# A change to a kernel

A Trainium2 kernel in Tile for eight cores. Each change is traced through the code before it is run; then its result is given, and at the end why.

## The inputs

From the reference program:

~~~python
D_MODEL = 1024
BATCH = 1
SEQ = 512
DEPTH = 1
CTX_LEN = 256
GRID_W = 64
H_A = 8
DK_A = 128
DV_A = 128
W_A = H_A * DV_A
QKV_A = 2 * H_A * DK_A + W_A
CONV_W = 5
H_B = 4
DQK_B = 128
DV_B = 256
W_B = H_B * DV_B
CHUNK = 64
EPS = 1e-6
COL_NAMES = ('a_q', 'a_k', 'a_v', 'a_z', 'a_beta', 'a_alpha',
             'b_q', 'b_k', 'b_v', 'b_o', 'b_z', 'b_i', 'b_f',
             'g_a', 'g_b')
COL_SIZES = (H_A * DK_A, H_A * DK_A, W_A, W_A, 2 * H_A, 2 * H_A,
             H_B * DQK_B, H_B * DQK_B, W_B, W_B, W_B, 2 * H_B, 2 * H_B,
             D_MODEL, D_MODEL)
COL_OFFSETS = tuple(int(o) for o in np.cumsum(COL_SIZES)[:-1])
N_COLS = int(sum(COL_SIZES))
kernel_name = 'hybrid_deltanet_mlstm_prefix_dit'
_drawn_inputs = setup_float32
def setup_float32(seed: int = 0) -> dict:
    key = jax.random.key(0)
    ks = jax.random.split(key, 20)
    f32 = jnp.float32
    def nrm(k, shape, s):
        return jax.random.normal(k, shape, f32) * s
    x = nrm(ks[0], (BATCH, SEQ, D_MODEL), 1.0)
    c = nrm(ks[1], (BATCH, D_MODEL), 1.0)
    ctx = nrm(ks[2], (BATCH, CTX_LEN, D_MODEL), 1.0)
    c_ctx = nrm(ks[3], (D_MODEL,), 1.0)
    ada_w = nrm(ks[4], (DEPTH, D_MODEL, 3 * D_MODEL), 0.5 * D_MODEL ** -0.5)
    ada_b = nrm(ks[5], (DEPTH, 3 * D_MODEL), 0.02)
    norm_g = 1.0 + nrm(ks[6], (DEPTH, D_MODEL), 0.02)
    w_in = nrm(ks[7], (DEPTH, D_MODEL, N_COLS), D_MODEL ** -0.5)
    conv_w = nrm(ks[8], (DEPTH, CONV_W, QKV_A), CONV_W ** -0.5)
    a_log = jnp.log(jax.random.uniform(ks[9], (DEPTH, 2, H_A), f32, 1.0, 16.0))
    dt = jnp.exp(jax.random.uniform(ks[10], (DEPTH, 2, H_A), f32,
                                    math.log(1e-3), math.log(1e-1)))
    dt_bias = dt + jnp.log(-jnp.expm1(-dt))
    norm_a_g = 1.0 + nrm(ks[11], (DEPTH, DV_A), 0.02)
    i_bias = nrm(ks[12], (DEPTH, 2, H_B), 0.1)
    f_bias = jnp.linspace(3.0, 6.0, H_B, dtype=f32) + nrm(ks[13], (DEPTH, 2, H_B), 0.1)
    norm_b_g = 1.0 + nrm(ks[14], (DEPTH, DV_B), 0.02)
    w_pa = nrm(ks[15], (DEPTH, W_A, D_MODEL), W_A ** -0.5)
    w_pb = nrm(ks[16], (DEPTH, W_B, D_MODEL), W_B ** -0.5)
    w_out = nrm(ks[17], (DEPTH, D_MODEL, D_MODEL), D_MODEL ** -0.5)
    final_g = 1.0 + nrm(ks[18], (D_MODEL,), 0.02)
    return {'x': x, 'c': c, 'ctx': ctx, 'c_ctx': c_ctx, 'ada_w': ada_w, 'ada_b': ada_b,
            'norm_g': norm_g, 'w_in': w_in, 'conv_w': conv_w, 'a_log': a_log,
            'dt_bias': dt_bias, 'norm_a_g': norm_a_g, 'i_bias': i_bias, 'f_bias': f_bias,
            'norm_b_g': norm_b_g, 'w_pa': w_pa, 'w_pb': w_pb, 'w_out': w_out,
            'final_g': final_g}
def setup_float32(seed=0):
    import zlib
    import numpy as np
    out = dict(_drawn_inputs(seed))
    spreads = {}
    factors = {'c_ctx': 3.429,
     'ada_b': 4.939,
     'norm_g': 8.0,
     'a_log': 2.745,
     'norm_a_g': 25.98,
     'i_bias': 33.117,
     'norm_b_g': 41.47,
     'final_g': 8.394}
    for name, (base, spread) in spreads.items():
        noise = np.random.default_rng([zlib.crc32(name.encode()), seed]).standard_normal(out[name].shape)
        drawn = base * np.exp(spread * noise) if base else spread * noise
        out[name] = __import__('jax').numpy.asarray(drawn.astype(out[name].dtype))
    for name, factor in factors.items():
        out[name] = (out[name] * factor).astype(out[name].dtype)
    return out
def setup_inputs():
    return {k: jnp.asarray(v).astype(jnp.bfloat16) for k, v in setup_float32(0).items()}
~~~

## The kernel

This version passes the check below. Parts that the changes do not touch are left out, as marked.

~~~python
import numpy as np, ml_dtypes
import concourse.bass as bass
from concourse import mybir
bf = mybir.dt.bfloat16
f32 = mybir.dt.float32
u16 = mybir.dt.uint16
A = mybir.AluOpType
AF = mybir.ActivationFunctionType
P = 128
G = [list(range(8))]
NEG = -1.0e30
EPS = 1e-6
# ... lines 13 to 21 left out
def _consts():
    i = np.arange(P)
    r, c = i[:, None], i[None, :]
    eye = (r == c)
# ... lines 26 to 38 left out
def kernel(tc, ins, outs):
# ... lines 40 to 43 left out
    PE, DV, ACT, PO, SP = nc.tensor, nc.vector, nc.scalar, nc.gpsimd, nc.sync
    def mm(out, lhsT, rhs, start=True, stop=True):
        return PE.matmul(out, lhsT=lhsT, rhs=rhs, start=start, stop=stop)
    def after(inst, earlier, sync=False):
        cls = mybir.DependencyClass.Sync if sync else mybir.DependencyClass.NoSync
        tc.add_manual_dep(inst.ins, earlier.ins.name, mybir.DependencyInfo(cls, mybir.DependencyReason.DATA), reason="order")
    LNEXP, SILU = "natural_log_exp_and_others", "silu_and_others"
    phases = []
    def phase(name):
        p = ACT.preload_act_table_set(name)
        if phases:
            for i in phases[-1][1]:
                after(p, i)
            after(p, phases[-1][0])
        phases.append((p, []))
    def act(out, in_, fn, **kw):
        i = ACT.activation(out, in_, fn, **kw)
        after(i, phases[-1][0])
# ... lines 62 to 69 stand in the diff
                "late": "late", "Cs": "six0", "Cb": "u0", "kth": "Wbk", "ktl": "Wbq",
# ... lines 71 to 77 stand in the diff
            return pjp.tile(list(shape), dt, name=nm, tag="pj")
        def pf(shape=(P, 512), dt=f32, nm="pf"):
            return pfp.tile(list(shape), dt, name=nm, tag="pf")
# ... lines 81 to 84 left out
        CB = S([P, 19, P], bf, "CB")
        CF = S([P, 3, P], f32, "CF")
# ... lines 87 to 132 left out
        ada2 = S([P, 8, P], bf, "ada2")
        gated.append(SP.dma_start(out=ada2[:], in_=adaw[:, :, own(2048)]))
        alg = S([P, 2], bf, "alg"); dtb = S([P, 2], bf, "dtb"); ibb = S([P, 2], bf, "ibb"); fbb = S([P, 2], bf, "fbb")
        nag = S([P, P], bf, "nag"); nbg = S([P, P], bf, "nbg"); fg = S([P, 512], bf, "fg"); xr = S([P, 512], bf, "xr")
        for t, nm in ((alg, "a_log"), (dtb, "dt_bias"), (ibb, "i_bias"), (fbb, "f_bias")):
# ... lines 138 to 143 left out
        def loadbig(name, src):
            wt = S([P, 8, 1024], bf, name)
            for q in range(4):
                gated.append(SP.dma_start(out=wt[:, 2 * q:2 * q + 2], in_=ins[src][0].rearrange("(k p) c -> p k c", p=P)[:, 2 * q:2 * q + 2]))
            return wt
        eye = CB[:, 0]
        U = [CB[:, 1], CB[:, 2]]
        V = [CB[:, 3], CB[:, 4]]
        NG = [CB[:, 5], CB[:, 6]]
        seq = [[0, 1, 2, 3, 4, 5], [1, 0, 5, 4, 3, 2]]
        ones = S([P, P], bf, "ones"); DV.memset(ones[:], 1.0)
        onesf = S([P, P], f32, "onesf"); DV.memset(onesf[:], 1.0)
        epsc = S([P, 1], f32, "epsc"); DV.memset(epsc[:], EPS)
# ... lines 157 to 165 left out
        with tc.collective(replica_groups=G, shared_outs=[ss8[:]], sems=1) as cc:
            (rs,) = cc.sems
            cc.remote_dma_broadcast_einops(ss8[:], ssx[:], remote_sem=rs, repeat="R p f -> S p R f")
            trig0 = cc.last_trigger
            cc.wait_inc(rs, 16, acquire=[ss8[:]])
# ... lines 171 to 187 left out
        def modcol(w, j, out):
            p = pj((P, 4))
            for k in range(8):
                mm(p[:], w[:, k], sc[:, k], k == 0, k == 7)
            DV.tensor_scalar(out, p[:, 0:2], RB[:, 1 + j:2 + j], None, A.add)
            DV.tensor_tensor(out, p[:, 2:4], out, A.add)
# ... lines 194 to 204 left out
        for v, (t0, n) in ((0, (2, 4)), (1, (0, 2))):
            px = pj((P, n * 128))
            for t in range(n):
# ... lines 208 to 210 left out
                mm(px[:, 128 * t:128 * t + 128], xl[:, t0 + t], eye, False, True)
            sl = slice(128 * t0, 128 * (t0 + n))
            act(hm[:, 0, sl], px[:], AF.Identity, bias=shf[:, v:v + 1], scale=sc1[:, v:v + 1])
            DV.scalar_tensor_tensor(uu[:, 0:n * 128], px[:], sc1[:, v:v + 1], hm[:, 0, sl], A.mult, A.subtract)
# ... lines 215 to 221 left out
        for q, dst in ((0, hT), (1, hTl)):
            with tc.collective(replica_groups=G, shared_outs=[dst[:]], sems=1) as cc:
                (rs,) = cc.sems
                cc.remote_dma_broadcast_einops(dst[:], hm[:, q], remote_sem=rs, repeat="R p f -> S p R f")
                trig.append(cc.last_trigger)
                cc.wait_inc(rs, 16, acquire=[dst[:]])
        dg = S([P, 15, P], bf, "dg")
        for j in (5, 6, 7, 8, 9, 10, 11, 12, 13, 14, 0, 1, 2, 3, 4):
            z0 = DV.tensor_scalar(dg[:, j], eye, RB[:, 4 + j:5 + j], None, A.mult)
            after(z0, last_hm)
        kraw = S([P, 776], bf, "kraw"); vraw = S([P, 776], bf, "vraw"); qraw = S([P, 516], bf, "qraw")
        for t, spots in ((kraw, (0, 258, 774)), (vraw, (0, 258, 774)), (qraw, (0, 514))):
# ... lines 234 to 240 stand in the diff
        eyeb = eye.unsqueeze(1).to_broadcast([P, 12, P])
        for l in range(7):
            z0 = DV.tensor_copy((zb[:, l] if l < 6 else Tb[:]).rearrange("p d c f -> p (d c) f"), eyeb)
            after(z0, last_hm)
        Uf = S([P, 2, P], f32, "Uf")
        DV.tensor_copy(Uf[:], CB[:, 1:3])
        warm = pf(nm="warm")
        for _ in range(12):
            mm(warm[:], eye, CB[:, 1:5].rearrange("p a b -> p (a b)"))
# ... lines 250 to 252 left out
        Wpa = loadbig("Wpa", "w_pa")
        DV.tensor_copy(Wz[:, :, 128:132].unsqueeze(3), S1[:].rearrange("p k (a h) -> p k a h", h=8)[:, :, :, bass.ds(vpid, 1)])
# ... lines 255 to 258 left out
        def gproj(w, src, out, evac):
            for k in range(8):
                mm(out, w[:, k], src(k), k == 0, k == 7)
                if k % 2:
                    if k == 7:
                        evac()
                    yield
        def run(g):
            for _ in g:
                pass
        fillers = []
        def fill(n):
            while n > 0 and fillers:
                try:
                    next(fillers[0])
# ... lines 274 to 279 stand in the diff
            p = pool((P, 512), nm=nm)
            yield from gproj(W[nm], lambda k: hT[:, k, ho:ho + n], p[:, 0:n], lambda: DV.tensor_copy(raw[:, ro:ro + n], p[:, 0:n]))
        def gconv(raw, dst, tap, base, do, n, pool=pj):
            p2 = pool((P, 512), nm="cv")
            for j in range(5):
                mm(p2[:, 0:n], dg[:, tap + j], raw[:, base + j:base + j + n], j == 0, j == 4)
                if j == 2:
                    yield
            act(dst[:, do:do + n], p2[:, 0:n], AF.Silu)
            yield
        Gc = S([P, 6, 4], f32, "Gc")
        pg_ = pj((P, 6, 4), nm="pgc")
# ... lines 292 to 295 left out
        run(gin("ak", kraw, 2, 0, 256))
        run(gin("ak", kraw, 262, 256, 512))
        def softplus_parts(y, name):
            ab = S([P, 6, 2], f32, "ab" + name); l1 = S([P, 6, 2], f32, "l1" + name)
            DV.scalar_tensor_tensor(ab[:], y, -1.0, y, A.mult, A.max)
            act(ab[:], ab[:], AF.Exp, scale=-1.0)
            act(l1[:], ab[:], AF.Ln, bias=onesf[:, 0:1])
            return l1
        Ya = S([P, 6, 2], f32, "Ya")
        DV.tensor_tensor(Ya[:], Gc[:, :, 2:4], dtb[:].unsqueeze(1).to_broadcast([P, 6, 2]), A.add)
        l1 = softplus_parts(Ya[:], "a")
        nA = S([P, 2], f32, "nA")
        act(nA[:], alg[:], AF.Exp)
# ... lines 309 to 311 left out
        DV.tensor_tensor(gg[:], gg[:], nA[:].unsqueeze(1).to_broadcast([P, 6, 2]), A.mult)
        ghi = S([P, 6, 2], bf, "ghi"); glo = S([P, 6, 2], bf, "glo")
        DV.tensor_copy(ghi[:], gg[:])
        DV.tensor_tensor(glo[:], gg[:], ghi[:], A.subtract)
        beta = S([P, 6, 2], f32, "beta")
        DV.tensor_scalar(beta[:], Gc[:, :, 0:2], -1.0, 80.0, A.mult, A.min)
        act(beta[:], beta[:], AF.Exp)
        DV.tensor_scalar(beta[:], beta[:], 1.0, None, A.add)
        DV.reciprocal(beta[:], beta[:])
        gvh = S([P, 2, 6, P], bf, "gvh"); gvl = S([P, 2, 6, P], bf, "gvl")
        for d in range(2):
# ... lines 323 to 332 stand in the diff
            for s, lh in enumerate((U[d], V[d], ones[:])):
                o = pn[:, 6 * (2 * s + d):6 * (2 * s + d) + 6]
                mm(o, lh, ghi[:, :, d], True, False)
                mm(o, lh, glo[:, :, d], False, True)
        eg = S([P, 3, 2, 6], f32, "eg")
        act(eg[:].rearrange("p a b c -> p (a b c)"), pn[:, 0:36], AF.Exp)
        E = S([P, 2, 6, P], bf, "E")
        for d in range(2):
            for h in range(2):
                p = pj((P, 3, P), nm="E")
                for i in range(3):
                    mm(p[:, i], U[d], gvh[:, d, 3 * h + i], True, False)
                    mm(p[:, i], U[d], gvl[:, d, 3 * h + i], False, True)
                act(E[:, d, 3 * h:3 * h + 3], p[:], AF.Exp)
        pk = pj((P, 16), nm="pk")
# ... lines 348 to 351 left out
        act(lnr[:, 0:6], pk[:, 0:6], AF.Ln, bias=epsc[:])
        act(rkq[:, 0:6], lnr[:, 0:6], AF.Exp, scale=-0.5)
        act(irk[:], lnr[:, 0:6], AF.Exp, scale=0.5)
        rk = rkq[:, 0:6]
        rkb = rk.unsqueeze(2).to_broadcast([P, 6, 2])
# ... lines 357 to 360 left out
        pkk = [pj((P, 3, P), nm="kk") for _ in range(2)]
        for c in range(6):
            mm(pkk[c // 3][:, c % 3], kc[:, 128 * c:128 * c + 128], kc[:, 128 * c:128 * c + 128])
# ... lines 364 to 385 stand in the diff
        qd = S([P, 2, 512], bf, "qd")
        rq = S([P, 4], f32, "rq")
# ... lines 388 to 392 left out
        def g_if():
            DV.tensor_copy(Wb[:, :, 384:388].unsqueeze(3), S2[:].rearrange("p k (a h) -> p k a h", h=4)[:, :, :, bass.ds(vhead, 1)])
            pif = pf((P, 6, 4), nm="pif")
            for t in range(6):
                for k in range(8):
                    mm(pif[:, t], tokpart(k, t), Wb[:, k, 384:388], k == 0, False)
                for k in range(8):
                    mm(pif[:, t], hTl[:, k, 128 * t:128 * t + 128], Wb[:, k, 384:388], False, k == 7)
                yield
            DV.tensor_copy(Mc[:], pif[:])
            DV.tensor_tensor(Yb[:], Mc[:, :, 2:4], fbb[:].unsqueeze(1).to_broadcast([P, 6, 2]), A.add)
            DV.tensor_tensor(ig[:], Mc[:, :, 0:2], ibb[:].unsqueeze(1).to_broadcast([P, 6, 2]), A.add)
            l1b = softplus_parts(Yb[:], "b")
            DV.scalar_tensor_tensor(lf[:], Yb[:], 0.0, l1b[:], A.min, A.subtract)
            for d in range(2):
                for n in range(1, 6):
                    c, cp = seq[d][n], seq[d][n - 1]
                    DV.tensor_tensor(lfp[:, c, d:d + 1], lfp[:, cp, d:d + 1], lf[:, cp, d:d + 1], A.add)
        def g_kt():
            p = pf((P, 6, P), bf, nm="kt")
            for t in range(6):
                PE.transpose(p[:, t], kc[:, 128 * t:128 * t + 128], eye)
                if t % 3 == 2:
                    if t == 5:
                        DV.tensor_copy(kt[:], p[:])
                        for c in (0, 1, 2, 5, 3, 4):
                            for d in range(2):
                                PO.tensor_scalar(KQ[:, d, c, 0], kt[:, c], ckd[:, c, d:d + 1], None, A.mult)
                        for c in range(6):
                            for d in range(2):
                                if c < 3:
                                    DV.tensor_scalar(KV[:, d, c, 0], kt[:, c], cke[:, c, d:d + 1], None, A.mult)
                                else:
                                    ACT.activation(KV[:, d, c, 0], kt[:, c], AF.Copy, scale=cke[:, c, d:d + 1])
                    yield
        def g_vt():
            p = pf((P, 6, P), bf, nm="vt")
            for t in range(6):
                PE.transpose(p[:, t], vc[:, 128 * t:128 * t + 128], eye)
                if t % 3 == 2:
                    if t == 5:
                        DV.tensor_copy(vt[:], p[:])
                        for c in range(6):
                            for d in range(2):
                                if c in (1, 5):
                                    ACT.activation(KV[:, d, c, 1], vt[:, c], AF.Copy, scale=cvb[:, c, d:d + 1])
                                else:
                                    DV.tensor_scalar(KV[:, d, c, 1], vt[:, c], cvb[:, c, d:d + 1], None, A.mult)
                    yield
        def g_q():
            yield from gin("aq", qraw, 2, 256, 512, pool=pf)
        def g_cq():
            yield from gconv(qraw, qc, 0, 0, 0, 512, pool=pf)
            DV.tensor_tensor(qsq[:], qc[:], qc[:], A.mult)
            for d in range(2):
                DV.tensor_tensor(qd[:, d], qc[:], EB[:, d].rearrange("p a b -> p (a b)"), A.mult)
        def g_kq():
            pq_ = pf((P, 16), nm="pq")
            for t in range(4):
                mm(pq_[:, t:t + 1], qsq[:, 128 * t:128 * t + 128], ones[:, 0:1])
            DV.tensor_copy(rq[:], pq_[:, 0:4])
            p = pf((P, 4, P), nm="kq")
            for i in range(4):
                mm(p[:, i], kc[:, 256 + 128 * i:384 + 128 * i], qc[:, 128 * i:128 * i + 128])
            for i in range(4):
                for d in range(2):
                    DV.scalar_tensor_tensor(KQ[:, d, 2 + i, 1], p[:, i], rk[:, 2 + i:3 + i], ET[:, d, i], A.mult, A.mult)
            yield
        kT = S([P, 768], bf, "kT"); qT = S([P, 512], bf, "qT")
        klo = S([P, 768], bf, "klo"); qlo = S([P, 512], bf, "qlo")
        def g_bqk(wn, hi, lo, o, n):
            p = pf((P, n), nm=wn)
            for q, hh in enumerate((hT, hTl)):
                for k in range(8):
# ... lines 467 to 472 left out
                    if k % 2 or n == 512:
                        if q and k == 7:
                            ACT.copy(hi[:, o:o + n], p[:])
# ... lines 476 to 488 stand in the diff
            pb = pf((P, 2, 6), nm="pb")
            for d in range(2):
                mm(pb[:, d], Uf[:, d], lf[:, :, d], True, False)
# ... lines 492 to 543 stand in the diff
                for i in range(4):
                    act(e[:, d, i], nMd[:, d, i], AF.Exp, bias=aa[:, 2 + i, d:d + 1])
            yield
        inter = ex[:, 8:16].rearrange("p (i d) -> p i d", d=2)
        vb = S([P, 6, P], bf, "vb")
        def g_bv():
            for t in range(6):
                p = pf((P, P), nm="bv")
                for k in range(8):
                    mm(p[:], tokpart(k, t), Wb[:, k, 0:128], k == 0, k == 7)
                    if k == 3:
                        yield
                ACT.copy(vb[:, t], p[:])
                yield
        zs = S([P, 4, P], bf, "zs")
        zb2 = S([P, 4, P], bf, "zb2"); ob = S([P, 4, P], f32, "ob")
        gsend = S([P, 8, 2, 64], bf, "gsend")
        def g_za():
            for t in range(4):
                p = pf((P, P), nm="za")
                for k in range(8):
                    mm(p[:], hT[:, k, 256 + 128 * t:384 + 128 * t], Wz[:, k, 0:128], k == 0, k == 7)
                    if k == 3:
                        yield
                act(zs[:, t], p[:], AF.Silu)
                yield
        def g_oz():
            for t in range(4):
                p = pf((P, 256), nm="boz")
                for k in range(8):
                    mm(p[:], hP[:, k, 128 * t:128 * t + 128], Wb[:, k, 128:384], k == 0, k == 7)
                    if k % 2 and k < 7:
                        yield
                act(ob[:, t], p[:, 0:128], AF.Tanh, scale=0.5)
                act(zb2[:, t], p[:, 128:256], AF.Silu)
                yield
        def g_g():
            for i, nm in enumerate(("ga", "gb")):
                p = pf(nm=nm)
                tg = S([P, 512], f32, "tg%d" % i)
                def evac():
                    act(tg[:], p[:], AF.Tanh, scale=0.5)
                    DV.tensor_scalar(gsend[:, :, i], tg[:].rearrange("p (s t) -> p s t", t=64), 0.5, 0.5, A.mult, A.add)
                for k in range(8):
                    mm(p[:], W[nm][:, k], hT[:, k, 256:768], k == 0, k == 7)
                    if k == 7:
                        evac()
                    yield
        def steps(g, n):
            for _ in range(n):
                try:
                    next(g)
                except StopIteration:
                    return
                yield
        def switch(name):
# ... lines 600 to 612 stand in the diff
            return t.rearrange("p c (n u b) -> p c n u b", u=2, b=b)[:, :, :, par]
        def half1(t, par, b):
            return t.rearrange("p (n u b) -> p n u b", u=2, b=b)[:, :, par]
        def zstep(l, d):
            b = 1 << l
            pz = 1 - d
            z = pj((P, 6, 64), nm="z")
            for c in range(6):
                mm(z[:, c].rearrange("p (n b) -> p n b", b=b), An[:, d, c], half1(eye if l == 0 else TT[:, d, c], pz, b))
            msk = half1(lvm[:, l, d], pz, b).unsqueeze(1).to_broadcast([P, 6, 64 // b, b])
            DV.copy_predicated(half(zb[:, l, d], pz, b), msk, z[:].rearrange("p c (n b) -> p c n b", b=b))
        def tstep(l, d):
# ... lines 625 to 627 left out
            if l:
                pt = pj((P, 6, 64), nm="ptT")
                for c in range(6):
                    mm(pt[:, c].rearrange("p (n b) -> p n b", b=b), Tb[:, d, c], half1(zl[:, c], pz, b))
                ACT.copy(half(TT[:, d], pz, b), pt[:].rearrange("p c (n b) -> p c n b", b=b))
            pq = pj((P, 6, 64), nm="ptN")
            for c in range(6):
# ... lines 635 to 652 stand in the diff
        z7 = S([P, 6, 64], bf, "z7")
        for d in range(2):
# ... lines 655 to 660 stand in the diff
        for d in range(2):
            lo = H[d]
            for c in range(6):
                mm(x7[lo, c], Tb[lo, d, c, lo], z7[lo, c])
        for d in range(2):
            (DV.tensor_copy if d else ACT.copy)(TT[H[d], d, :, H[1 - d]], x7[H[d]])
        fill(3)
        wu = S([P, 2, 6, 2, P], bf, "wu")
        for c in (0, 1, 5, 2, 3, 4):
            p = pj((P, 2, 2, P), nm="wu")
            for d in range(2):
                mm(p[:, d].rearrange("p a b -> p (a b)"), TT[:, d, c], KV[:, d, c].rearrange("p a b -> p (a b)"))
            if c in (1, 2, 4):
                DV.tensor_scalar(wu[:, :, c], p[:], irk[:, c:c + 1], None, A.mult)
            else:
                ACT.activation(wu[:, :, c], p[:], AF.Copy, scale=irk[:, c:c + 1])
            if c in (5, 3):
                fill(1)
        MT = S([P, 2, 6, P], bf, "MT"); Qt = S([P, 2, 6, P], bf, "Qt")
        Sd = S([P, 2, 6, P], bf, "Sd")
        def mq(n):
            p = pj((P, 2, 256), nm="MQ")
            for d in range(2):
                c = seq[d][n]
# ... lines 685 to 690 left out
            for d in range(2):
                c = seq[d][n]
                if n < 5:
                    DV.scalar_tensor_tensor(MT[:, d, c], eye, eg[:, 2, d, c:c + 1], p[:, d, 0:128], A.mult, A.subtract)
            return p
        def qtil(n, p):
            for d in range(2):
                c = seq[d][n]
                DV.tensor_tensor(Qt[:, d, c], qd[:, d, 128 * (c - 2):128 * (c - 2) + 128], p[:, d, 128:256], A.subtract)
        def sstep(n):
            p = pj((P, 2, P), nm="Sd")
            for d in range(2):
                c = seq[d][n]
                mm(p[:, d], KQ[:, d, c, 0], wu[:, d, c, 1], True, n == 0)
                if n > 0:
                    mm(p[:, d], MT[:, d, c], Sd[:, d, n], False, True)
            ACT.copy(Sd[:, :, n + 1], p[:])
        sstep(0)
        m1 = mq(1)
        fill(2)
        sstep(1)
        pm_ = mq(2)
        fill(2)
        qtil(2, pm_)
        for n in range(2, 5):
            sstep(n)
            pm_ = mq(n + 1)
            fill(3)
            qtil(n + 1, pm_)
        fill(2)
        po = pj((P, 4, P), nm="po")
        for i in range(4):
            c = 2 + i
            for d in range(2):
# ... lines 725 to 733 stand in the diff
            mm(p_qk[:, i], kT[:, ks], qT[:, qs], True, False)
            mm(p_qk[:, i], kT[:, ks], qlo[:, qs], False, False)
            mm(p_qk[:, i], klo[:, ks], qT[:, qs], False, True)
        kth = S([P, 6, P], bf, "kth"); ktl = S([P, 6, P], bf, "ktl")
        for src, dst in ((kT, kth), (klo, ktl)):
            p = pj((P, 6, P), bf, nm="kthl")
# ... lines 740 to 745 stand in the diff
        wl = wblk[:, 3072:4096].rearrange("p (d i t) -> p d i t", d=2, t=P)
        VW = [S([P, 5, 130], bf, "VW%d" % d) for d in range(2)]
        for d in range(2):
            w = ex[:, 16 + 5 * d:21 + 5 * d]
            DV.tensor_copy(VW[d][:, :, 128], w)
            DV.tensor_tensor(VW[d][:, :, 129], w, VW[d][:, :, 128], A.subtract)
            for n in range(5):
                if d == 0:
                    DV.tensor_scalar(VW[d][:, n, 0:128], vb[:, seq[d][n]], w[:, n:n + 1], None, A.mult)
                else:
                    ACT.activation(VW[d][:, n, 0:128], vb[:, seq[d][n]], AF.Copy, scale=w[:, n:n + 1])
        for d in range(2):
            DV.tensor_tensor(wf[:, d], p_qk[:], e[:, d], A.mult)
            ACT.copy(wh[:, d], wf[:, d])
        fill(6)
        Cs = S([P, 2, 5, 130], f32, "Cs")
        for n in range(5):
            p = pj((P, 2, 130), nm="Cs")
            for d in range(2):
                c = seq[d][n]
# ... lines 766 to 772 left out
            fill(2)
        Cb = S([P, 2, 4, P], bf, "Cb")
        nn = S([P, 2, 4], f32, "nn"); nhl = S([P, 2, 4, 2], bf, "nhl")
        for d in range(2):
            ACT.copy(Cb[:, d], Cs[:, d, 1:5, 0:128])
        DV.tensor_tensor(nn[:], Cs[:, :, 1:5, 128], Cs[:, :, 1:5, 129], A.add)
        DV.tensor_copy(nhl[:, :, :, 0], nn[:])
        DV.tensor_tensor(nhl[:, :, :, 1], nn[:], nhl[:, :, :, 0], A.subtract)
        for d in range(2):
            DV.tensor_tensor(wl[:, d], wf[:, d], wh[:, d], A.subtract)
# ... lines 783 to 789 stand in the diff
                mm(pa[:, i], qT[:, 128 * i:128 * i + 128], Cb[:, d, n])
            pab.append((pa, pb_))
        pden = pj((P, 2, 2, 4, 2), nm="pden")
        for d in range(2):
            for i in range(4):
                qs = slice(128 * i, 128 * i + 128)
                n = seq[d].index(2 + i) - 2
# ... lines 797 to 804 left out
        DV.tensor_tensor(dn2[:], den[:], em[:].rearrange("p i d -> p d i"), A.max)
        DV.scalar_tensor_tensor(den[:], den[:], -1.0, dn2[:], A.mult, A.max)
# ... lines 807 to 849 stand in the diff
            cc.remote_dma_broadcast_einops(ssall[:], ssb[:], remote_sem=rs, repeat="R p f -> S p R f")
            cc.wait_inc(rs, 16, acquire=[ssall[:]])
        ssp = S([P, 2, 5], f32, "ssp")
        DV.tensor_copy(ssp[:].unsqueeze(1), ssall[:].rearrange("p (h u) f -> p h u f", u=2)[:, bass.ds(vhead, 1)])
        rb = S([P, 4], f32, "rb")
        DV.tensor_tensor(rb[:], ssp[:, 0, 0:4], ssp[:, 1, 0:4], A.add)
        act(rb[:], rb[:], AF.Ln, bias=epsc[:], scale=1.0 / 256)
        act(rb[:], rb[:], AF.Exp, scale=-0.5)
        DV.scalar_tensor_tensor(gzb, ob[:], 1.0, zb2[:], A.add, A.mult)
        nbh = S([P, P], f32, "nbh")
        DV.tensor_scalar(nbh[:], nbg[:], 0.5, None, A.mult)
        DV.tensor_tensor(gzb, gzb, nbh[:].unsqueeze(1).to_broadcast([P, 4, P]), A.mult)
        yb = S([P, 4, P], bf, "yb")
        pyb = pj((P, 4, P), bf)
        for i in range(4):
            DV.scalar_tensor_tensor(yb[:, i], hb[:, i], rb[:, i:i + 1], gzb[:, i], A.mult, A.mult)
# ... lines 866 to 879 stand in the diff
            p = pj((P, 8, 64))
            for n in range(8):
                for k in range(8):
                    mm(p[:, n], w[:, k, 128 * n:128 * n + 128], r[:, k], k == 0, k == 7)
            t = S([P, 8, 64], f32, "yt%d" % i)
            DV.tensor_tensor(t[:], p[:], grecv[:, :, i], A.mult)
# ... lines 886 to 890 left out
        pg = pj()
        for h in range(2):
            for q in range(4):
                mm(pg[64 * h:64 * h + 64, 128 * q:128 * q + 128], gcol[:, 4 * h + q:4 * h + q + 1].to_broadcast([P, 64]), eye)
        gate = S([P, 512], f32, "gate")
        ACT.copy(gate[:], pg[:])
        pout = pj()
        for k in range(8):
            for h in range(2):
                mm(pout[64 * h:64 * h + 64, :], yT[:, k], Wo[:, k, 512 * h:512 * h + 512], k == 0, k == 7)
# ... lines 901 to 906 left out
        pf = pj((P, 1))
# ... lines 908 to 914 left out
        with tc.collective(replica_groups=G, shared_outs=[fall[:]], sems=1) as cc:
            (rs,) = cc.sems
            cc.remote_dma_broadcast_einops(fall[:], fin[:], remote_sem=rs, repeat="R p f -> S p R f")
            cc.wait_inc(rs, 16, acquire=[fall[:]])
# ... lines 919 to 925 left out
~~~

## The check

Each version is built for the chip and then run in the instruction-level simulator with its race detector on. The run must end, and the outputs must be finite and agree with the reference within bounds. A version can fail by a data race, a semaphore race, a deadlock, NaN or inf, wrong values, a read of memory that it has not written, or a refusal by the build. The simulator fills memory that was never written with NaN and refuses most reads of bytes that still belong to an earlier tile. Tile gives a tile its slot at its first write; tiles of one tag take their slots in the order in which the code first writes them, while other ready work may be reordered; a deadlock over slots is found when the kernel is built.

## Change 1, to the kernel above

~~~diff
--- before.py
+++ after.py
@@ -62,8 +62,8 @@
         phases[-1][1].append(i)
         return i
     sb_cm = tc.sbuf_pool(name="sb", bufs=1)
-    pj_cm = tc.psum_pool(name="pj", bufs=6)
-    pf_cm = tc.psum_pool(name="pf", bufs=2)
+    pj_cm = tc.psum_pool(name="pj", bufs=5)
+    pf_cm = tc.psum_pool(name="pf", bufs=3)
     with sb_cm as sb, pj_cm as pjp, pf_cm as pfp, tc.manual_schedule(engines={mybir.EngineType.PE}):
         TAGS = {"hTl": "hl", "wblk": "hl", "zb": "zbwo", "Wpb": "zbwo", "hT": "hw", "Wo": "hw",
                 "ada": "six0", "KV": "six0", "hP": "hpf", "fall": "hpf",
@@ -71,7 +71,7 @@
                 "VW0": "ksq", "VW1": "kraw", "klo": "vraw", "qlo": "qraw",
                 "gvh": "t3a", "MT": "t3a", "gvl": "t3b", "Qt": "t3b", "E": "t3c", "Sd": "t3c", "junk4": "t3c",
                 "kt": "xs", "vt": "xh", "arow": "hm", "Wa3": "six1", "wu": "six1", "uu": "j0", "tg0": "j0", "yb": "j0", "tg1": "j1", "ybs": "j1",
-                "ET": "u0", "EB": "u1", "gz": "u1", "dg": "dgn", "yt1": "eaa", "ob": "eaa", "Uf": "ufn", "nbh": "ufn"}
+                "ET": "u0", "EB": "u1", "oa": "u1", "dg": "dgn", "yt1": "eaa", "ob": "eaa", "Uf": "ufn", "nbh": "ufn"}
         def S(shape, dt, name):
             return sb.tile(shape, dt, name=name, tag=TAGS.get(name, name))
         def pj(shape=(P, 512), dt=f32, nm="pj"):
@@ -234,7 +234,7 @@
             for s in spots:
                 w = 4 if s == 258 else 2
                 DV.memset(t[:, s:s + w], 0.0)
-        acol = S([P, 6, 64], f32, "acol")
+        acol = S([P, 2, 32], f32, "acol")
         DV.memset(acol[:], 0.0)
         zb = S([P, 6, 2, 6, P], bf, "zb")
         Tb = S([P, 2, 6, P], bf, "Tb")
@@ -274,6 +274,13 @@
                     n -= 1
                 except StopIteration:
                     fillers.pop(0)
+        def a2a(src, name):
+            dst = S([P, 8, 64], bf, name)
+            with tc.collective(replica_groups=G, shared_outs=[dst[:]], sems=1) as cc:
+                (rs,) = cc.sems
+                cc.remote_dma_broadcast_einops(dst[:], src, remote_sem=rs, rearrange="R p S f -> S p R f")
+                cc.wait_inc(rs, 16, acquire=[dst[:]])
+            return dst
         kc = S([P, 768], bf, "kc"); vc = S([P, 768], bf, "vc"); qc = S([P, 512], bf, "qc")
         ksq = S([P, 768], bf, "ksq"); qsq = S([P, 512], bf, "qsq")
         def gin(nm, raw, ro, ho, n, pool=pj):
@@ -323,10 +330,11 @@
             for gsrc, gdst in ((ghi, gvh), (glo, gvl)):
                 DV.tensor_tensor(gdst[:, d], V[d].unsqueeze(1).to_broadcast([P, 6, P]), gsrc[:, :, d:d + 1].to_broadcast([P, 6, P]), A.mult)
         phase(SILU)
+        run(gin("av", vraw, 2, 0, 256))
         run(gconv(kraw, kc, 5, 0, 0, 256))
         run(gconv(kraw, kc, 5, 260, 256, 512))
         DV.tensor_tensor(ksq[:], kc[:], kc[:], A.mult)
-        run(gin("av", vraw, 2, 0, 256))
+        run(gin("av", vraw, 262, 256, 512, pool=pf))
         phase(LNEXP)
         pn = pj((P, 64), nm="pn")
         for d in range(2):
@@ -364,22 +372,26 @@
         for d in range(2):
             for c in range(6):
                 DV.scalar_tensor_tensor(An[:, d, c], pkk[c // 3][:, c % 3], nb2[:, c, d:d + 1], E[:, d, c], A.mult, A.mult)
-        run(gin("av", vraw, 262, 256, 512, pool=pf))
         ET = S([P, 2, 4, P], bf, "ET"); EB = S([P, 2, 4, P], bf, "EB")
-        for d in range(2):
-            p = pf((P, 4, P), nm="ET")
-            for i in range(4):
-                mm(p[:, i], gvh[:, d, 2 + i], U[d], True, False)
-                mm(p[:, i], gvl[:, d, 2 + i], U[d], False, False)
-                mm(p[:, i], eye, NG[d], False, True)
-            act(ET[:, d], p[:], AF.Exp)
-            p = pf((P, 4, P), nm="EB")
-            for i in range(4):
-                mm(p[:, i], ghi[:, 2 + i, d:d + 1].to_broadcast([P, P]), U[d], True, False)
-                mm(p[:, i], glo[:, 2 + i, d:d + 1].to_broadcast([P, P]), U[d], False, True)
-            act(EB[:, d], p[:], AF.Exp)
         DV.scalar_tensor_tensor(cke[:], nb2[:], -1.0, eg[:, 0].rearrange("p d c -> p c d"), A.mult, A.mult)
         DV.tensor_tensor(ckd[:], eg[:, 1].rearrange("p d c -> p c d"), rkb, A.mult)
+        def g_et():
+            for d in range(2):
+                p = pf((P, 4, P), nm="ET")
+                for i in range(4):
+                    mm(p[:, i], gvh[:, d, 2 + i], U[d], True, False)
+                    mm(p[:, i], gvl[:, d, 2 + i], U[d], False, False)
+                    mm(p[:, i], eye, NG[d], False, True)
+                    if i == 1:
+                        yield
+                act(ET[:, d], p[:], AF.Exp)
+                yield
+                p = pf((P, 4, P), nm="EB")
+                for i in range(4):
+                    mm(p[:, i], ghi[:, 2 + i, d:d + 1].to_broadcast([P, P]), U[d], True, False)
+                    mm(p[:, i], glo[:, 2 + i, d:d + 1].to_broadcast([P, P]), U[d], False, True)
+                act(EB[:, d], p[:], AF.Exp)
+                yield
         kt = S([P, 6, P], bf, "kt"); vt = S([P, 6, P], bf, "vt")
         KV = S([P, 2, 6, 2, P], bf, "KV")
         KQ = S([P, 2, 6, 2, P], bf, "KQ")
@@ -476,13 +488,14 @@
                             DV.tensor_tensor(lo[:, o:o + n], p[:], hi[:, o:o + n], A.subtract)
                         yield
         bc = S([P, 6, 2], f32, "bc"); aa = S([P, 6, 2], f32, "aa")
-        arow = S([64, 768], f32, "arow")
+        arow = S([64, P], f32, "arow"); rowx = S([1, 64], f32, "rowx"); mpc = S([64, 1], f32, "mpc")
+        DV.memset(rowx[:], 0.0)
         late = S([P, 4, 512], f32, "late")
         nMd = late[:, 0:2].rearrange("p d (i t) -> p d i t", t=P)
         hb = late[:, 2].rearrange("p (i t) -> p i t", t=P)
         gzb = late[:, 3].rearrange("p (i t) -> p i t", t=P)
         Mcb = S([P, 2, 6], f32, "Mcb")
-        Mcol = S([P, 4, 2], f32, "Mcol"); mcol = S([P, 4, 2], f32, "mcol"); em = S([P, 4, 2], f32, "em")
+        Mcol = S([P, 4, 2], f32, "Mcol"); Mrv = S([P, 4], f32, "Mrv"); mcol = S([P, 4, 2], f32, "mcol"); em = S([P, 4, 2], f32, "em")
         ex = S([P, 36], f32, "ex"); exa = S([P, 36], f32, "exa")
         e = S([P, 2, 4, P], f32, "e")
         def g_sc1():
@@ -492,52 +505,60 @@
                 mm(pb[:, d], onesf[:], lfp[:, :, d], False, True)
             DV.tensor_copy(bc[:], pb[:].rearrange("p d c -> p c d"))
             DV.tensor_tensor(aa[:], ig[:], bc[:], A.subtract)
-            DV.tensor_copy(acol[:].rearrange("p c (d z) -> p c d z", z=32)[:, :, :, 0], aa[:])
+            DV.tensor_copy(acol[:, 0, 0:6], aa[:, :, 0])
+            DV.tensor_copy(acol[:, 1, 0:2], aa[:, 0:2, 1][:, ::-1])
+            DV.tensor_copy(acol[:, 1, 2:6], aa[:, 2:6, 1][:, ::-1])
             yield
         def g_sc2():
-            for n0, n1 in ((0, 2), (2, 6)):
-                pr = pf((P, 512), nm="pr")
-                for n in range(n0, n1):
-                    for d in range(2):
-                        mm(pr[32 * d:32 * d + 32, 128 * (n - n0):128 * (n - n0) + 128], acol[:, seq[d][n], 32 * d:32 * d + 32], CF[:, d])
-                    if n % 2:
-                        if n == n1 - 1:
-                            ACT.copy(arow[:, 128 * n0:128 * n1], pr[0:64, 0:128 * (n1 - n0)])
+            pr = pf((64, P), nm="pr")
+            for d in range(2):
+                mm(pr[32 * d:32 * d + 32], acol[:, d], CF[:, d])
+            DV.tensor_copy(arow[:], pr[:])
+            DV.tensor_tensor_scan(arow[:], arow[:], arow[:], NEG, A.max, A.max)
+            yield
+        def g_sc3():
+            pr2 = pf((1, 64), nm="pr2")
+            mm(pr2[:], arow[:, 127:128], CF[0:64, 0, 0:64])
+            for d in range(2):
+                DV.tensor_tensor_scan(rowx[:, 32 * d + 1:32 * d + 7], pr2[:, 32 * d:32 * d + 6], pr2[:, 32 * d:32 * d + 6], 0.0, A.max, A.max)
+            yield
+        def g_sc4():
+            pmp = pf((64, 1), nm="pmp")
+            mm(pmp[:], rowx[:], onesf[0:1, 0:1])
+            pmc = pf((P, 2, 6), nm="pmc")
+            mm(pmc[:], onesf[0:1, :], rowx[:].rearrange("p (d n) -> p d n", d=2)[:, :, 1:7])
+            DV.tensor_copy(mpc[:], pmp[:])
+            DV.tensor_scalar(arow[:], arow[:], mpc[:], None, A.max)
+            DV.tensor_copy(Mcb[:], pmc[:])
+            yield
+        def g_sc5():
+            pmt = pf((P, 64), nm="pmt")
+            mm(pmt[:], arow[:], CF[0:64, 0, 0:64])
+            DV.tensor_copy(Mcol[:, :, 0], pmt[:, 2:6])
+            DV.tensor_copy(Mrv[:], pmt[:, 34:38][:, ::-1])
+            yield
+            for d in range(2):
+                pM = pf((P, 4, P), nm="pM")
+                for i in range(4):
+                    n = seq[d].index(2 + i)
+                    row = arow[:] if d == 0 else arow[:, ::-1]
+                    mm(pM[:, i], CF[0:64, 0, 32 * d + n:32 * d + n + 1].to_broadcast([64, P]), row)
+                    if i % 2:
+                        if i == 3:
+                            DV.scalar_tensor_tensor(nMd[:, d], NG[d].unsqueeze(1).to_broadcast([P, 4, P]), 1.0, pM[:], A.mult, A.subtract)
                         yield
-            DV.tensor_tensor_scan(arow[:], arow[:], arow[:], 0.0, A.max, A.max)
-        def g_sc3():
-            for d in range(2):
-                row = arow[32 * d:32 * d + 1, 256:768]
-                if d == 1:
-                    row = row[:, ::-1]
-                pM = pf(nm="pM")
-                mm(pM[:], onesf[32 * d:32 * d + 1, :], row)
-                DV.scalar_tensor_tensor(nMd[:, d], NG[d].unsqueeze(1).to_broadcast([P, 4, P]), 1.0, pM[:].rearrange("p (a b) -> p a b", b=P), A.mult, A.subtract)
-                yield
-                psm = pf((P, 64), nm="psm")
-                mm(psm[:, 16:22], onesf[32 * d:32 * d + 1, :], arow[32 * d:32 * d + 1, 127:768:128])
-                for i in range(4):
-                    n0 = 256 + 128 * i if d == 0 else 640 - 128 * i
-                    mm(psm[:, i:i + 1], arow[32 * d:32 * d + 1, n0:n0 + 128], onesf[32 * d:32 * d + 1, 0:1])
-                DV.tensor_copy(Mcol[:, :, d], psm[:, 0:4])
-                DV.tensor_copy(Mcb[:, d], psm[:, 16:22])
-                yield
-        def g_sc4():
+        def g_sc6():
             prv = pf((P, 4), nm="prv")
-            mm(prv[:], CF[:, 1], Mcol[:, :, 1])
+            mm(prv[:], CF[:, 1], Mrv[:])
             DV.tensor_copy(Mcol[:, :, 1], prv[:])
             DV.tensor_tensor(mcol[:], Mcol[:], bc[:, 2:6], A.add)
             DV.tensor_scalar(exa[:, 0:8].rearrange("p (i d) -> p i d", d=2), mcol[:], -1.0, 80.0, A.mult, A.min)
             for d in range(2):
                 Mp = Mcb[:, d, 1:5] if d == 0 else Mcb[:, d, 1:5][:, ::-1]
                 DV.tensor_tensor(exa[:, 8 + d:16:2], Mp, Mcol[:, :, d], A.subtract)
-                if d == 0:
-                    DV.tensor_tensor(exa[:, 16:21], aa[:, 0:5, 0], Mcb[:, 0, 0:5], A.subtract)
-                else:
-                    DV.tensor_tensor(exa[:, 21:23], aa[:, 0:2, 1][:, ::-1], Mcb[:, 1, 0:2], A.subtract)
-                    DV.tensor_tensor(exa[:, 23:26], aa[:, 3:6, 1][:, ::-1], Mcb[:, 1, 2:5], A.subtract)
-                DV.tensor_tensor(exa[:, 26 + 5 * d:30 + 5 * d], Mcb[:, d, 0:4], Mcb[:, d, 1:5], A.subtract)
-                DV.memset(exa[:, 30 + 5 * d:31 + 5 * d], 0.0)
+            DV.tensor_tensor(exa[:, 16:26].rearrange("p (d n) -> p d n", d=2), acol[:, :, 0:5], Mcb[:, :, 0:5], A.subtract)
+            DV.memset(exa[:, 26:36], 0.0)
+            DV.tensor_tensor(exa[:, 26:36].rearrange("p (d n) -> p d n", d=2)[:, :, 0:4], Mcb[:, :, 0:4], Mcb[:, :, 1:5], A.subtract)
             act(ex[:], exa[:], AF.Exp)
             DV.tensor_scalar(em[:], ex[:, 0:8].rearrange("p (i d) -> p i d", d=2), 128.0 ** 0.5, None, A.mult)
             for d in range(2):
@@ -600,13 +621,13 @@
             phase(name)
             return
             yield
-        run(g_if())
-        phase(SILU)
         g1 = g_bqk("bk", kT, klo, 0, 256)
         g2 = g_bqk("bk", kT, klo, 256, 512)
         g3 = g_bqk("bq", qT, qlo, 0, 512)
-        fillers += [gconv(vraw, vc, 10, 0, 0, 256, pool=pf), gconv(vraw, vc, 10, 260, 256, 512, pool=pf), g_kt(), g_sc1(), g_q(), g_sc2(), g_cq(), g_vt(), g1, steps(g2, 4),
-                    switch(LNEXP), g_sc3(), g_kq(), steps(g2, 8), g_sc4(), steps(g2, 99), g3, g_bv(), switch(SILU), g_g(), g_za(), g_oz()]
+        fillers += [g_et(), g_kt(), g_if(), g_q(), g_sc1(), steps(g1, 4), g_sc2(), switch(SILU),
+                    gconv(vraw, vc, 10, 0, 0, 256, pool=pf), gconv(vraw, vc, 10, 260, 256, 512, pool=pf), g_cq(),
+                    g_sc3(), steps(g1, 2), g_sc4(), steps(g1, 99), g_vt(), switch(LNEXP), g_sc5(), steps(g2, 2), g_sc6(), g_kq(), steps(g2, 99), switch(SILU),
+                    g3, g_bv(), g_g(), g_za(), g_oz()]
         lvm = CB[:, 7:19].rearrange("p (l d) c -> p l d c", d=2).bitcast(u16)
         TT = zb[:, 0]
         def half(t, par, b):
@@ -635,18 +656,16 @@
                 mm(pq[:, c].rearrange("p (n b) -> p n b", b=b), zl[:, c], half1(eye if l == 0 else Tb[:, d, c], pt_, b))
             ACT.copy(half(Tb[:, d], pt_, b), pq[:].rearrange("p c (n b) -> p c n b", b=b))
         zstep(0, 0)
+        fill(1)
         for l in range(6):
-            if l:
-                fill(2)
-            else:
-                fill(4)
+            zstep(l, 1)
             tstep(l, 0)
-            zstep(l, 1)
-            fill(2)
+            fill(2 if l else 3)
+            if l < 5:
+                zstep(l + 1, 0)
             tstep(l, 1)
             if l < 5:
-                zstep(l + 1, 0)
-        fill(1)
+                fill(2)
         H = (slice(0, 64), slice(64, 128))
         z7p = pj((P, 6, 64), nm="z7")
         x7 = pj((P, 6, 64), nm="x7")
@@ -655,6 +674,8 @@
             lo, hi = H[d], H[1 - d]
             for c in range(6):
                 mm(z7p[lo, c], An[hi, d, c, lo], TT[hi, d, c, hi])
+            if d == 0:
+                fill(1)
         for d in range(2):
             (DV.tensor_copy if d else ACT.copy)(z7[H[d]], z7p[H[d]])
         fill(3)
@@ -725,9 +746,33 @@
                 n = seq[d].index(c)
                 mm(po[:, i], KQ[:, d, c, 1], wu[:, d, c, 1], d == 0, False)
                 mm(po[:, i], Qt[:, d, c], Sd[:, d, n], False, d == 1)
-        while len(fillers) > 3:
-            fill(1)
         junk3 = S([P, P], bf, "junk3")
+        oa = S([P, 4, P], f32, "oa")
+        ACT.copy(oa[:], po[:])
+        ssb = S([P, 5], f32, "ssb")
+        fill(999)
+        grecv = S([P, 8, 2, 64], bf, "grecv")
+        with tc.collective(replica_groups=G, shared_outs=[grecv[:]], sems=1) as cc:
+            (rs,) = cc.sems
+            cc.remote_dma_broadcast_einops(grecv[:].rearrange("p r a t -> p r (a t)"), gsend[:].rearrange("p r a t -> p r (a t)"), remote_sem=rs, rearrange="R p S f -> S p R f")
+            cc.wait_inc(rs, 16, acquire=[grecv[:]])
+        gcl = S([P, 2], f32, "gcl")
+        modcol(ada2, 2, gcl[:])
+        DV.tensor_copy(ssb[:, 4:5], gcl[:, 0:1])
+        Wpb = loadbig("Wpb", "w_pb")
+        Wo = loadbig("Wo", "w_out")
+        phase(LNEXP)
+        DV.tensor_tensor(zs[:], zs[:], nag[:].unsqueeze(1).to_broadcast([P, 4, P]), A.mult)
+        ssa = S([P, 4], f32, "ssa")
+        act(rq[:], rq[:], AF.Ln, bias=epsc[:])
+        act(rq[:], rq[:], AF.Exp, scale=-0.5)
+        DV.tensor_scalar(rq[:], rq[:], 128.0 ** -0.5, None, A.mult)
+        for i in range(4):
+            ACT.activation(junk3[:], oa[:, i], AF.Square, scale=rq[:, i:i + 1], accum_out=ssa[:, i:i + 1])
+        ra = S([P, 4], f32, "ra")
+        act(ra[:], ssa[:], AF.Ln, bias=epsc[:], scale=1.0 / 128)
+        act(ra[:], ra[:], AF.Exp, scale=-0.5)
+        DV.tensor_tensor(ra[:], ra[:], rq[:], A.mult)
         p_qk = pj((P, 4, P), nm="qk")
         for i in range(4):
             ks, qs = slice(256 + 128 * i, 384 + 128 * i), slice(128 * i, 128 * i + 128)
@@ -740,6 +785,14 @@
             for c in range(6):
                 PE.transpose(p[:, c], src[:, 128 * c:128 * c + 128], eye)
             ACT.copy(dst[:], p[:])
+        ya = S([P, 4, P], bf, "ya")
+        pya = pf((P, 4, P), bf, nm="pya")
+        for i in range(4):
+            DV.scalar_tensor_tensor(ya[:, i], oa[:, i], ra[:, i:i + 1], zs[:, i], A.mult, A.mult)
+            PE.transpose(pya[:, i], ya[:, i], eye)
+        yas = S([P, 512], bf, "yas")
+        DV.tensor_copy(yas[:], pya[:].rearrange("p a b -> p (a b)"))
+        yar = a2a(yas[:].rearrange("p (s t) -> p s t", t=64), "yar")
         wblk = S([P, 4096], bf, "wblk")
         wf = wblk[:, 0:2048].bitcast(f32).rearrange("p (d i t) -> p d i t", d=2, t=P)
         wh = wblk[:, 2048:3072].rearrange("p (d i t) -> p d i t", d=2, t=P)
@@ -783,7 +836,7 @@
         fill(6)
         pab = []
         for d in range(2):
-            pa = pj((P, 4, P), nm="pa"); pb_ = pj((P, 4, P), nm="pb")
+            pa = pj((P, 4, P), nm="pa"); pb_ = pf((P, 4, P), nm="pb")
             for i in range(4):
                 n = seq[d].index(2 + i) - 2
                 mm(pb_[:, i], wh[:, d, i], vb[:, 2 + i])
@@ -807,43 +860,11 @@
         rd = S([P, 2, 4], f32, "rd"); rdi = S([P, 2, 4], f32, "rdi")
         DV.reciprocal(rd[:], den[:])
         DV.tensor_tensor(rdi[:], rd[:], inter.rearrange("p i d -> p d i"), A.mult)
-        ssb = S([P, 5], f32, "ssb")
         for i in range(4):
             ACT.activation(hb[:, i], pab[0][0][:, i], AF.Copy, scale=rdi[:, 0, i:i + 1])
             for pp, rr in ((pab[0][1], rd[:, 0]), (pab[1][0], rdi[:, 1]), (pab[1][1], rd[:, 1])):
                 DV.scalar_tensor_tensor(hb[:, i], pp[:, i], rr[:, i:i + 1], hb[:, i], A.mult, A.add)
             ACT.activation(junk3[:], hb[:, i], AF.Square, accum_out=ssb[:, i:i + 1])
-        fill(999)
-        grecv = S([P, 8, 2, 64], bf, "grecv")
-        with tc.collective(replica_groups=G, shared_outs=[grecv[:]], sems=1) as cc:
-            (rs,) = cc.sems
-            cc.remote_dma_broadcast_einops(grecv[:].rearrange("p r a t -> p r (a t)"), gsend[:].rearrange("p r a t -> p r (a t)"), remote_sem=rs, rearrange="R p S f -> S p R f")
-            cc.wait_inc(rs, 16, acquire=[grecv[:]])
-        gcl = S([P, 2], f32, "gcl")
-        modcol(ada2, 2, gcl[:])
-        DV.tensor_copy(ssb[:, 4:5], gcl[:, 0:1])
-        Wpb = loadbig("Wpb", "w_pb")
-        Wo = loadbig("Wo", "w_out")
-        phase(LNEXP)
-        gz = S([P, 4, P], f32, "gz")
-        DV.tensor_tensor(gz[:], zs[:], nag[:].unsqueeze(1).to_broadcast([P, 4, P]), A.mult)
-        ssa = S([P, 4], f32, "ssa")
-        act(rq[:], rq[:], AF.Ln, bias=epsc[:])
-        act(rq[:], rq[:], AF.Exp, scale=-0.5)
-        DV.tensor_scalar(rq[:], rq[:], 128.0 ** -0.5, None, A.mult)
-        for i in range(4):
-            ACT.activation(junk3[:], po[:, i], AF.Square, scale=rq[:, i:i + 1], accum_out=ssa[:, i:i + 1])
-        ra = S([P, 4], f32, "ra")
-        act(ra[:], ssa[:], AF.Ln, bias=epsc[:], scale=1.0 / 128)
-        act(ra[:], ra[:], AF.Exp, scale=-0.5)
-        DV.tensor_tensor(ra[:], ra[:], rq[:], A.mult)
-        ya = S([P, 4, P], bf, "ya")
-        pya = pj((P, 4, P), bf, nm="pya")
-        for i in range(4):
-            DV.scalar_tensor_tensor(ya[:, i], po[:, i], ra[:, i:i + 1], gz[:, i], A.mult, A.mult)
-            PE.transpose(pya[:, i], ya[:, i], eye)
-        yas = S([P, 512], bf, "yas")
-        DV.tensor_copy(yas[:], pya[:].rearrange("p a b -> p (a b)"))
         ssall = S([P, 8, 5], f32, "ssall")
         with tc.collective(replica_groups=G, shared_outs=[ssall[:]], sems=1) as cc:
             (rs,) = cc.sems
@@ -866,14 +887,6 @@
             PE.transpose(pyb[:, i], yb[:, i], eye)
         ybs = S([P, 8, 64], bf, "ybs")
         DV.tensor_copy(ybs[:].rearrange("p s w -> p w s"), pyb[:].rearrange("p a b -> p (a b)").rearrange("p (w s) -> p w s", s=8))
-        def a2a(src, name):
-            dst = S([P, 8, 64], bf, name)
-            with tc.collective(replica_groups=G, shared_outs=[dst[:]], sems=1) as cc:
-                (rs,) = cc.sems
-                cc.remote_dma_broadcast_einops(dst[:], src, remote_sem=rs, rearrange="R p S f -> S p R f")
-                cc.wait_inc(rs, 16, acquire=[dst[:]])
-            return dst
-        yar = a2a(yas[:].rearrange("p (s t) -> p s t", t=64), "yar")
         ybr = a2a(ybs[:], "ybr")
         yy = []
         for r, w, i in ((yar, Wpa, 0), (ybr, Wpb, 1)):
~~~

### Trace

1. The hunks in order.
   - Pools: `pj` goes from 6 to 5 bufs, `pf` from 2 to 3.
   - Tags: `oa` takes `gz`'s place in `u1`. `acol` shrinks to [128,2,32].
   - `a2a` is defined earlier. The "av" projections move around the `kraw` convolutions.
   - The ET/EB block becomes the filler `g_et`.
   - `arow` becomes [64,128]; `rowx`, `mpc`, `Mrv` are new. `g_sc1` to `g_sc4` become `g_sc1` to `g_sc6`.
   - `run(g_if())` and `phase(SILU)` go, and the `fillers` list is reordered.
   - The zstep/tstep loop and its `fill` counts change. One `fill(1)` is added inside the z7 loop.
   - The a-path tail moves ahead of `p_qk`, with `po` copied to `oa`. `pya` and `pb_` use `pf`.

2. PSUM slots. Which fillers hold a `pf` tile across others? `steps(g1, 4)` leaves g1's tile open while `g_sc2`, two `gconv`, `g_cq` and `g_sc3` each take one. `g_sc4` then takes `pmp` and `pmc`: 1 + 2 = 3 tiles for 3 bufs. With g2 open, `g_kq` has `pq_` and `p`, again 3 at most. In `pj`, the `ACT.copy(oa[:], po[:])` lets `po` go early, and the two `pb_` are in `pf`. No cycle appears in the printed lines.

3. New gate rows. `acol[:, 1, 0:2]` receives chunks 1,0 and `acol[:, 1, 2:6]` receives 5,4,3,2, which is `seq[1]`. Columns 6..31 keep zeros from `DV.memset(acol[:], 0.0)`. `pr[32 * d:32 * d + 32]` fills all 64 rows, so `arow` is fully written. In `rowx`, slots 32d+1..32d+6 come from the scan and the rest from `DV.memset(rowx[:], 0.0)`. Whether CF[:,0] is the identity stands in left-out lines; its use as the forward row map fits that.

4. Operand legality of `DV.tensor_tensor_scan(rowx[...], pr2[...], pr2[...], 0.0, A.max, A.max)`. Both tensor inputs lie in PSUM. The Trainium skill's page "PSUM — Partial Sum Buffer" says a VectorE instruction may take at most one tensor input from PSUM, the second being read as zeros without an error. With initial 0.0 the state is never below 0, so max(max(state, x), 0) equals the intended running maximum. Values survive; whether the builder refuses the form is not shown, so a possible refusal remains.

5. zstep/tstep order. For l=0: `zstep(0, 0)`, `zstep(0, 1)`, `tstep(0, 0)`, `zstep(1, 0)`, `tstep(0, 1)`. For l=3, `zstep(3, 1)` follows `tstep(2, 1)`, and `zstep(4, 0)` follows `tstep(3, 0)`. At l=5 no zstep(6,0) is made. Each direction d touches only its own slices of TT and Tb, so the level dependencies hold.

6. Activation tables. `g_et` and `g_if` use Exp/Ln before `switch(SILU)`. The convolutions come after it, `g_sc6` after `switch(LNEXP)`, and `g_g`, `g_za`, `g_oz` after the last `switch(SILU)`. Each sits in its phase.

7. Fillers against their consumers. Who writes KV's second part, and when? `g_kt` writes `KV[:, d, c, 0]`; only `g_vt` writes `KV[:, d, c, 1]`, on t == 5. The main line reads both in `mm(p[:, d]..., TT[:, d, c], KV[:, d, c].rearrange("p a b -> p (a b)"))`. Fillers are Python generators, so the write exists only once `fill` has advanced that far; `n -= 1` counts one yield. Yields in the new list, running total:
   - `g_et`: 3 per d: 6.
   - `g_kt`: 2: 8.
   - `g_if`: 6: 14.
   - `g_q`: 4: 18.
   - `g_sc1`: 19.
   - `steps(g1, 4)`: 23.
   - `g_sc2`: 24; the switch yields nothing.
   - two `gconv`: 2 each: 28.
   - `g_cq`: 30.
   - `g_sc3`: 31.
   - `steps(g1, 2)`: 33.
   - `g_sc4`: 34.
   - `steps(g1, 99)`: g1 has 8 yields (n=256, odd k, two halves), 6 spent, 2 left: 36.
   - `g_vt`: 2: 38, the KV writes falling in advance 38.

8. Advances before the first wu matmul. The opening `fill(1)` gives 1. Trip l=0: 3 + 2, total 6. Trips l=1..4: 2 + 2 each, total 22. Trip l=5: `fill(2)` only, total 24. The z7 loop with d == 0 adds 1: 25. The `fill(3)` after the z7 copies gives 28, and the `fill(3)` after the TT copies gives 31. The left-out lines 625 to 627 are the three that must define `b`, `pz`, `pt_` and `zl`, and the diff hunks cover the rest of this stretch.

9. Does the same count agree with the starting version? There `g_vt` ends at 2+2+2+1+4+3+2+2 = 18. The fills before wu were 6 + 5×4 + 1 + 3 + 3 = 33. So g_vt was done with room to spare, and the method matches the version that passes.

10. The consequence. At advance 31 the list stands at the yield of `g_sc3`; `g_vt` has not started. The wu order is c = 0, 1, 5, fill(1), 2, 3, fill(1), 4, so even the last trip has only 33 of the 38 advances. All six chunks read `KV[:, d, c, 1]` with no earlier write of those bytes under that name. Tile can order only accesses already traced, so the later `g_vt` writes become successors of these reads. KV shares tag `six0` with `ada`; the 256 bytes per (d, c) of part 1 are either `ada`'s leftovers or never written.

11. Remaining places. `sstep` and `mq` use `wu`, already spoiled. KQ part 0 comes from `g_kt`, done at advance 8. For KQ part 1, `g_kq` ends at advance 47. Fills after wu total 33 + 2 + 2 + 3×3 + 2 = 48 before `po`, so `po`'s own read of it is in time. The main line's reads of `ex` and the tail follow `fill(999)`. `oa` waits behind EB's reader `g_cq`, traced well before.

12. Weighing. Step 10 is certain on every schedule, since the trace order itself lacks the write; it shows as a read of bytes of KV that were not written or still hold `ada`. Step 4's double PSUM input could draw a refusal at build, but that is only possible. NaN or wrong numbers would be later effects of the same read. The forecast is a failure by reading unwritten or foreign memory.

Verdict before the run: it reads memory that it has not written, or goes out of bounds (chance of passing: 4 in 100).

### Result

The version was refused by the build.

~~~text
AssertionError: tensor_tensor_scan: data0 and data1 cannot both be in PSUM
~~~

## Trying a fix

Step 4 names it: both data operands in `g_sc3` are `pr2`, in PSUM. The zeroed SBUF slice of `rowx` can serve as data1. Steps 7 to 10 found the next fault: `g_vt` ends at advance 38, wu starts at 31; `g_kq`, at 47, likely also misses `mq(2)` at 37.

~~~diff
--- before.py
+++ after.py
@@ -521,5 +521,5 @@
             mm(pr2[:], arow[:, 127:128], CF[0:64, 0, 0:64])
             for d in range(2):
-                DV.tensor_tensor_scan(rowx[:, 32 * d + 1:32 * d + 7], pr2[:, 32 * d:32 * d + 6], pr2[:, 32 * d:32 * d + 6], 0.0, A.max, A.max)
+                DV.tensor_tensor_scan(rowx[:, 32 * d + 1:32 * d + 7], pr2[:, 32 * d:32 * d + 6], rowx[:, 32 * d + 1:32 * d + 7], 0.0, A.max, A.max)
             yield
         def g_sc4():
@@ -626,6 +626,6 @@
         g3 = g_bqk("bq", qT, qlo, 0, 512)
         fillers += [g_et(), g_kt(), g_if(), g_q(), g_sc1(), steps(g1, 4), g_sc2(), switch(SILU),
-                    gconv(vraw, vc, 10, 0, 0, 256, pool=pf), gconv(vraw, vc, 10, 260, 256, 512, pool=pf), g_cq(),
-                    g_sc3(), steps(g1, 2), g_sc4(), steps(g1, 99), g_vt(), switch(LNEXP), g_sc5(), steps(g2, 2), g_sc6(), g_kq(), steps(g2, 99), switch(SILU),
+                    gconv(vraw, vc, 10, 0, 0, 256, pool=pf), gconv(vraw, vc, 10, 260, 256, 512, pool=pf), g_vt(), g_cq(), g_kq(),
+                    g_sc3(), steps(g1, 2), g_sc4(), steps(g1, 99), switch(LNEXP), g_sc5(), steps(g2, 2), g_sc6(), steps(g2, 99), switch(SILU),
                     g3, g_bv(), g_g(), g_za(), g_oz()]
         lvm = CB[:, 7:19].rearrange("p (l d) c -> p l d c", d=2).bitcast(u16)
~~~

The scan then has one PSUM input, and its zeros leave a maximum that starts at 0.0 unchanged. `g_vt` ends at advance 30, before wu at 31; `g_kq` ends at 33, before `mq(2)` at 37. With g1's tile open, `g_kq` holds three `pf` tiles, exactly the bufs. The scan writes over data1 in place, as the `arow` scan does. A race or slot cycle in the large reordering, unseen until now, is the main risk. Chance of passing: 72 in 100.

The patched version passed the check.

The run confirms that the build takes the scan with its second input in `rowx`; it was not on a chip. The patch cures the fault. "before `mq(2)` at 37" is false: 31 + 2 + 2 makes 35, still after `g_kq` at 33. That `mq(2)` reads KQ part 1 rests on left-out lines. The new filler order, tested only with the scan, gives up the later places of `g_vt` and `g_kq`; `g_vt` keeps one advance of margin.

## Why change 1 failed

The rule is one of operand memory: a VectorE instruction takes at most one tensor input from PSUM, and the builder enforces it for this scan during the build, before any simulation. Giving the same slice twice still counts as two inputs. Before the change the only printed scan also took one tensor twice, but that tensor was `arow`, which is in SBUF; this is what protected it.

On a chip. The build refuses this version, so no program exists and nothing reaches a chip.

The trace in hindsight. Step 4 found the line and the rule, then left the refusal open, and step 12 ranked it "only possible". Operand memories are fixed by the code, and a refusal precedes every simulated read, so a refusal by the build had to rank above a read of unwritten memory.

The second fault, step 10, recounts correctly: `g_vt` writes KV part 1 in advance 38, and 31 advances precede the first wu matmul. No run shows its outcome alone. The patched version does not have it, since `g_vt` there ends at advance 30.

Step 11 is likely incomplete on KQ part 1. It tested only the reads for `po`. At `mq(2)` 35 advances have passed, while `g_kq` writes in advance 47. The matmuls in `mq` are left out, but `qtil` uses their second half. In the patched version `g_kq` ends at advance 33.

Step 1 is also inexact: only the a-path tail up to `ra` moves ahead of `p_qk`; `ya`, `pya`, `yas` and the `a2a` for `yar` come after `p_qk` and the `kthl` transposes. The verdict does not rest on this.

To carry over. When a new VectorE instruction with two tensor inputs reads a matmul result directly, check the pool of each input, the same slice given twice included. For `tensor_tensor_scan` two PSUM inputs are refused at build, ahead of any fault that appears only in the run.
